# A change to a kernel

A Trainium2 kernel in raw Bass. Each change is traced through the code before it is run; then its result is given, and at the end why.

## The inputs

From the reference program:

~~~python
D_MODEL = 1024
BATCH = 1
SEQ = 128
DEPTH = 2
DEC_BATCH = 1
DEC_SEQ = 256
PAST_LEN = 128
GRID_W = 64
CHUNK = 128
Q_BLOCK = 128
SGU_GROUPS = 4
SGU_WIDTH = 256
MLA_HEADS = 4
MLA_Q_LORA = 256
MLA_KV_LORA = 128
MLA_NOPE = 64
MLA_ROPE = 32
MLA_V = 64
NA_HEADS = 4
NA_HEAD_DIM = 64
NA_WIN_ROWS = 8
NA_WIN_COLS = 16
DIFF_HEADS = 4
DIFF_QK_DIM = 64
DIFF_V_DIM = 2 * DIFF_QK_DIM
N_BRANCHES = 4
PEER_HEADS = 8
PEER_N_KEYS = 128
PEER_N_EXPERTS = PEER_N_KEYS * PEER_N_KEYS
PEER_KEY_DIM = 256
PEER_TOPK = 16
PEER_TOKEN_BLOCK = 128
ROPE_THETA = 10000.0
LN_EPS = 1e-6
NEG_BIG = -1e30
DEEPNORM_ALPHA = (2 * DEPTH) ** 0.25
DEEPNORM_BETA = (8 * DEPTH) ** -0.25
SPLITS = (SGU_WIDTH, SGU_WIDTH,
          MLA_Q_LORA, MLA_KV_LORA, MLA_ROPE,
          NA_HEADS * NA_HEAD_DIM, NA_HEADS * NA_HEAD_DIM, NA_HEADS * NA_HEAD_DIM,
          DIFF_HEADS * 2 * DIFF_QK_DIM, DIFF_HEADS * 2 * DIFF_QK_DIM, DIFF_HEADS * DIFF_V_DIM)
IN_WIDTH = sum(SPLITS)
~~~

The reference program's inputs, by name, type and shape:

~~~text
x_prompt: float32 [1, 128, 1024]
x_sample: float32 [1, 256, 1024]
cache_mla_ckv: float32 [1, 2, 128, 128]
cache_mla_krope: float32 [1, 2, 128, 32]
cache_na_k: float32 [1, 2, 128, 4, 64]
cache_na_v: float32 [1, 2, 128, 4, 64]
cache_diff_k: float32 [1, 2, 128, 4, 128]
cache_diff_v: float32 [1, 2, 128, 4, 128]
c: float32 [1, 1024]
c_ctx: float32 [1024]
w_mod: float32 [2, 1024, 6144]
b_mod: float32 [2, 6144]
w_in: float32 [2, 1024, 3232]
sgu_norm_g: float32 [2, 256]
sgu_w: float32 [2, 4, 128, 128]
sgu_b: float32 [2, 4, 128]
mla_q_norm_g: float32 [2, 256]
mla_w_uq: float32 [2, 256, 384]
mla_kv_norm_g: float32 [2, 128]
mla_w_ukv: float32 [2, 128, 512]
na_rpb: float32 [2, 4, 15, 31]
diff_lambda_q1: float32 [2, 64]
diff_lambda_k1: float32 [2, 64]
diff_lambda_q2: float32 [2, 64]
diff_lambda_k2: float32 [2, 64]
diff_norm_g: float32 [2, 128]
w_branch_a: float32 [2, 256, 1024]
w_branch_b: float32 [2, 256, 1024]
w_branch_c: float32 [2, 256, 1024]
w_branch_d: float32 [2, 512, 1024]
w_gate: float32 [2, 1024, 4096]
b_gate: float32 [2, 4096]
w_out: float32 [2, 1024, 1024]
ln1_g: float32 [2, 1024]
ln1_b: float32 [2, 1024]
peer_w_q: float32 [2, 1024, 2048]
peer_subkeys: float32 [2, 8, 2, 128, 128]
peer_u: float32 [2, 16384, 1024]
peer_v: float32 [2, 16384, 1024]
ln2_g: float32 [2, 1024]
ln2_b: float32 [2, 1024]
~~~

## The kernel

This version passes the check below. Parts that the changes do not touch are left out, as marked.

~~~python
from contextlib import ExitStack
import math
import numpy as np
import concourse.bass as bass
from concourse import mybir
F32 = mybir.dt.float32
I32 = mybir.dt.int32
U32 = mybir.dt.uint32
ALU = mybir.AluOpType
ACT = mybir.ActivationFunctionType
AX = mybir.AxisListType
P = 128
D = 1024
KD = D // P
DEPTH = 2
NT = 3
GRID_W = 64
EPS = 1e-6
ALPHA = (2 * DEPTH) ** 0.25
HEADS = 4
NOPE, ROPE, MV = 64, 32, 64
MQK = NOPE + ROPE
NA_D = 64
DQK, DV = 64, 128
PH, TOPK, NKEYS = 8, 16, 128
NEXP = NKEYS * NKEYS
KSEL = PH * TOPK
NEG_BIG = -1e30
LOWEST = -3.0e38
IN_W = 3232
AU, AV, CQ, CKV, KR, NQ, NK, NV, DQ, DK, DVO = 0, 256, 512, 768, 896, 928, 1184, 1440, 1696, 2208, 2720
C_CKV, C_KR, C_NK, C_NV, C_DK, C_DV, C_W = 0, 128, 160, 416, 672, 1184, 1696
OUT_A, OUT_B, OUT_C, OUT_D = 0, 256, 512, 768
# ... lines 34 to 36 left out
W_SLOT = 1024
W_RING = 6
TT_FIRST = [0, 3, 7, 11]
B_NQ, B_NK, B_DQ, B_DK, TT_BLOCKS = 3, 5, 7, 11, 15
TT_SRC = [[CQ, CQ + 128, CKV], [NQ, NQ + 128, NK, NK + 128],
          [DQ + 128 * i for i in range(4)], [DK + 128 * i for i in range(4)]]
TT_CACHE = {0: [(2, C_CKV)], 1: [(2, C_NK), (3, C_NK + 128)], 3: [(i, C_DK + 128 * i) for i in range(4)]}
BRANCH_K = [2, 2, 2, 4]
HEAD_LAG = 2
P_BUFS = 6
SMALL_UQ, SMALL_KV = 0, 1
S_UKV, S_SW = 0, 512
STAGES = [(0, (0,)), (0, (1, 2)), (1, (0,)), (1, (1, 2))]
LATENT, CONTEXT = (1, 3), (0, 2)
EXPERT_TILES = [(0, 0), (0, 1), (0, 2), (1, 0), (1, 1), (1, 2)]
TILE_NO = {lt: n for n, lt in enumerate(EXPERT_TILES)}
TILES = len(EXPERT_TILES)
ALL_EXPERTS = KSEL * TILES
SMALL = 8
TIGHT = (0, 3)
PAIR = 2
STEP_EXPERTS = [tuple(range(e, e + PAIR)) for e in range(0, ALL_EXPERTS, PAIR)]
ALL_STEPS = len(STEP_EXPERTS)
STEP_OF = {e: g for g, es in enumerate(STEP_EXPERTS) for e in es}
FIRST_STEP = [STEP_OF[KSEL * n] for n in range(TILES)] + [ALL_STEPS]
def done_at(tight, packed):
    out = []
    for g, es in enumerate(STEP_EXPERTS):
        n = es[0] // KSEL
        at = g + (tight if n in TIGHT else packed)
        out.append(max(at, out[-1] + (g == FIRST_STEP[n])) if out else at)
    return out
GELU_AT, WTS_AT, DIAG_AT, SUM_AT = done_at(1, 1), done_at(2, 1), done_at(3, 2), done_at(4, 2)
PLACES = SUM_AT[-1] + 1
def steps_at(when):
    out = [[] for _ in range(PLACES)]
    for p, g in enumerate(when):
        out[g].append(p)
    return out
GELU_IN, WTS_IN, DIAG_IN, SUM_IN = steps_at(GELU_AT), steps_at(WTS_AT), steps_at(DIAG_AT), steps_at(SUM_AT)
V_LAG = 6
U_SMALL, V_SMALL = 4, 7
RINGS = U_SMALL + V_SMALL
MORE = 5
PACKED = RINGS // 2 + MORE
MORE_AT = 13184
def row_slots():
    slot, use, before, uses, last = {}, {}, {}, {}, {}
    for n in range(TILES):
        for k in range(KSEL):
            e = KSEL * n + k
            if n in TIGHT:
                takes = [("u", e, k % U_SMALL, (k % U_SMALL,)), ("v", e, U_SMALL + k % V_SMALL, (U_SMALL + k % V_SMALL,))]
            else:
                c = 2 * ((k + RINGS // 2) % PACKED)
                takes = [("uv", e, RINGS + c // 2, (c, c + 1) if c < RINGS - 1 else (c + 1, c + 2))]
            for what, e, at, cells in takes:
                key = (what, e)
                slot[key] = at
                uses[at] = use[key] = uses.get(at, 0) + 1
                before[key] = [x for i, x in enumerate(last.get(c) for c in cells) if x and x not in [last.get(c) for c in cells[:i]]]
                for c in cells:
                    last[c] = key
    return slot, use, before
ROW_SLOT, ROW_USE, ROW_BEFORE = row_slots()
def rows_of_dot(e):
    return ("u" if e // KSEL in TIGHT else "uv", e)
def rows_of_sum(e):
    return ("v" if e // KSEL in TIGHT else "uv", e)
M_BANKS = 6
HEAD_GROUPS = 4
HG = PH // HEAD_GROUPS
TOPK_PIECES = 15
BEST_PIECE = 11
def spread(ap, axis, n):
    shape = list(ap.shape)
    shape[axis] = n
    return ap.broadcast_to(shape)
def heads_of(m):
    return [(i, kind, h) for kind in "BCD" for i in range(len(STAGES[m][1])) for h in range(HEADS)]
def head_step(m, w):
    heads = heads_of(m)
    scores = [("s", m, w, n) for n in range(2 if heads[w][1] == "D" else 1)] if w < len(heads) else []
    pt = [("pt", m, w - HEAD_LAG)] if 0 <= w - HEAD_LAG < len(heads) else []
    o = [("o", m, w - HEAD_LAG - 1)] if w > HEAD_LAG else []
    return scores, pt + o
def branch_items(m, b):
    ot = [("ot", m, b, k) for k in range(BRANCH_K[b])]
# ... lines 125 to 135 left out
def gates_first(m):
    return [("gate", m, 0, n) for n in range(4)]
def middle_order(m):
    heads = heads_of(m)
    per = len(heads) // 3
    for w in range(len(heads) + HEAD_LAG + 1):
# ... lines 142 to 144 left out
        if i == 0:
# ... lines 146 to 149 left out
            for n, x in enumerate(late):
                share[wait + n * (steps - wait) // len(late)].append(x)
        yield from scores
        yield from share[i]
        yield from rest
def mod_stage(l):
    return CONTEXT[l]
def modt(l, j):
    return ("modt", mod_stage(l), j, l)
def mod_by_vector(l, j):
    return l == 0 and j >= 4
def mod_items(l, parts):
    out, parts = [], list(parts)
    for n, j in enumerate(parts):
        if mod_by_vector(l, j):
            out += [("macc", mod_stage(l), j, k, l) for k in range(2)] + [modt(l, j)]
        else:
            out += [("mod", mod_stage(l), j, l)] + ([modt(l, parts[n - 1])] if n else [])
    return out if mod_by_vector(l, parts[-1]) else out + [modt(l, parts[-1])]
def stage_items(m):
    l, tiles = STAGES[m]
    T = len(tiles)
# ... lines 172 to 204 left out
    def proj(j):
        return [("proj", 1, j, i) for i in range(len(latent))]
# ... lines 207 to 221 left out
WORK = work()
PLACE = {x: n for n, x in enumerate(WORK)}
def cost(x):
    T = len(STAGES[x[1]][1])
    return {"mod": 7, "modt": 1, "macc": 6, "hT": 1, "proj": 7, "norms": 12 * T, "gate": 1.8 * T, "sgu": 1, "tt": 1,
            "mq": 2, "kv": 1, "mqt": 1, "mkt": 1, "s": 1.5, "pt": 1, "o": 1, "ot": 1, "br": 0.6 * T, "outs": 8, "gb": 1.5,
            "mix": 7, "ln1": 9, "h2T": 2, "h2": 1, "pq": 1.8 * T, "ps": 1, "topk": 12 / HEAD_GROUPS}.get(x[0], 0)
def deal(first, last, steps):
    total = sum(cost(x) for x in WORK[first:last])
    out, done, n = [], 0.0, first
    for i in range(len(steps)):
        while n < last and done < total * (i + 1) / len(steps):
            done += cost(WORK[n])
            n += 1
        out.append(n)
    return out
def schedule():
    at = [0] * PLACES
    begin = [PLACE[("begin", m)] for m in range(4)] + [len(WORK)]
    spare, start = 12, 4
    for m in CONTEXT:
        n0 = TILE_NO[(STAGES[m][0], 0)]
        lo = FIRST_STEP[n0]
        body = range(lo + (start if m else 0), FIRST_STEP[n0 + 1])
        first = begin[m + 1] if m else PLACE[("topk", m, 0, 1, 3)]
        for n in range(lo, body.start):
            at[n] = begin[m + 1]
        for n, place in zip(body, deal(first, PLACE[("topk", m + 1, 0, 0, 0)], body)):
            at[n] = place
        first, last = PLACE[("topk", m + 1, 0, 1, 2)], begin[min(m + 3, 4)]
        body = range(FIRST_STEP[n0 + 1], FIRST_STEP[n0 + (3 if m == 0 else 2)] - spare)
        for n, place in zip(body, deal(first, last, body)):
            at[n] = place
        for n in range(body.stop, min(FIRST_STEP[n0 + 3] + start, PLACES)):
            at[n] = last
    assert at == sorted(at)
    return at
def finish_items(n):
    return [("fsum", n)] + [("fg", n, q) for q in range(2)] + [("fin", n)] + [("fl", n, q) for q in range(4)]
FINISH_AT = {SUM_AT[FIRST_STEP[n + 1] - 1]: n for n in range(TILES)}
def program():
    at, g, out = schedule(), 0, []
    for place in range(len(WORK) + 1):
        while g < len(at) and at[g] <= place:
            out.append(("step", g))
            if g in FINISH_AT:
                out += finish_items(FINISH_AT[g])
            g += 1
        out += WORK[place:place + 1]
    return out
PROGRAM = program()
LATENT_SHARE = {"proj": (1, 1), "mix": (1, 1), "pq": (1, 1), "gate": (1, 1), "br": (1, 1), "ps": (1, 1), "h2": (1, 1),
                "s": (2, 3), "pt": (2, 3), "o": (2, 3), "ot": (2, 3), "tt": (2, 3), "kv": (2, 3), "mqt": (2, 3), "mkt": (2, 3)}
def vector_sums():
    at, out = schedule(), []
    for e in range(ALL_EXPERTS):
        k, place = e % KSEL, at[SUM_AT[STEP_OF[e]]]
        x = WORK[place] if place < len(WORK) else ("end", -1)
        n, of = LATENT_SHARE.get(x[0], (0, 1)) if x[1] in LATENT else (0, 1) if x[0] in ("topk", "norms", "ln1") else (1, 4)
        out.append(SMALL <= k and (k + 1) * n // of > k * n // of)
    return out
VECTOR_SUM = vector_sums()
def by_vector(e):
    return VECTOR_SUM[e]
SUM_NO, _sums = [], {True: 0, False: 0}
for _e in range(ALL_EXPERTS):
    SUM_NO.append(_sums[by_vector(_e)])
    _sums[by_vector(_e)] += 1
def sums_before(e, vector):
    return sum(by_vector(i) == vector for i in range(e))
XN_NO, _made = {}, 0
for _x in WORK:
    if _x[0] == "begin":
        for _i in range(len(STAGES[_x[1]][1])):
            _made += 1
            XN_NO["hT", _x[1], _i] = _made
    elif _x[0] == "ln1":
        _made += 1
        XN_NO["h2T", _x[1], _x[2]] = _made
EXPERT_WORK = ("step", "fsum", "fg", "fin", "fl")
FIXED_BY = {"proj": "a", "gate": "a", "sgu": "v", "mq": "v", "kv": "a", "mqt": "v", "mkt": "a", "pt": "a", "ot": "a",
            "gb": "a", "o": "v", "br": "v", "mix": "v", "fg": "a", "fl": "v"}
def evacuator(x):
    kind = x[0]
    if kind in ("hT", "h2T", "h2", "ps"):
        return "av"[x[3] % 2]
    if kind == "pq":
        return "av"[x[2] % 2]
    if kind in ("mod", "modt"):
        return "a" if x[3] else "v"
    if kind == "tt":
        return "v" if x[3] == 0 else "a"
    if kind == "s":
        i, what, h = heads_of(x[1])[x[2]]
        return "v" if what == "C" and x[1] in LATENT else "p"
    return FIXED_BY[kind]
NO_PSUM = ("begin", "macc", "norms", "outs", "ln1_rows", "ln1", "topk", "step", "fsum", "fin")
ITEMS = [x for x in PROGRAM if x[0] not in NO_PSUM]
INDEX = {x: n for n, x in enumerate(ITEMS)}
EVAC_BY = [evacuator(x) for x in ITEMS]
EVAC_COUNT = []
_seen = {"v": 0, "a": 0, "p": 0}
for _w in EVAC_BY:
    _seen[_w] += 1
    EVAC_COUNT.append(_seen[_w])
ROWS = [x[1:] for x in WORK if x[0] == "s"]
ROW_NO = {x: n for n, x in enumerate(ROWS)}
LOCAL = {x: n - ROW_NO[(x[0], 0, 0)] for n, x in enumerate(ROWS)}
D_HEADS = [x for x in ROWS if heads_of(x[0])[x[1]][1] == "D" and x[2] == 0]
C_HEADS = [x for x in ROWS if heads_of(x[0])[x[1]][1] == "C" and x[0] in LATENT]
SLOTS = []
# ... lines 333 to 352 left out
SLOT_OF = {s: n for n, s in enumerate(SLOTS)}
HEAD_SLOTS = W_RING + RINGS * D // W_SLOT
HEAD_LAST = max(n for n, s in enumerate(SLOTS) if s[1] == 0)
# ... lines 356 to 379 left out
        of = BRANCH_K[s[2]] // 2
# ... lines 381 to 386 left out
PACK = ([("mod", j, q) for j in range(12) for q in range(4)] + [("in", j, q) for j in range(7) for q in range(4)]
# ... lines 388 to 390 left out
PACK_OF = {s: n for n, s in enumerate(PACK)}
def slot_width(s):
    if s[0] == "small" and s[2] == SMALL_UQ:
        return 768
    if s[0] == "in":
        return 2 * min(512, IN_W - 512 * s[2])
    return W_SLOT
# ... lines 398 to 403 left out
        def take(n):
            at[0] += n
            return at[0] - n
        def region(o, n):
            assert o + n <= words
            return work[:, o:o + n]
# ... lines 410 to 412 left out
        self.proj = region(po, T * IN_W).rearrange("p (t n) -> p t n", t=T)
# ... lines 414 to 453 left out
        self.ln1 = region(po + D, 2 * D)
# ... lines 455 to 467 left out
M_WORDS = 25952
HEAD_BASE = 10560
def build(nc, a, outs):
    with ExitStack() as ctx:
        def sb(name, words, dt=F32):
            return ctx.enter_context(nc.sbuf_tensor(name, [P, words], dt))
        def sem(name):
            return ctx.enter_context(nc.semaphore(name))
# ... lines 476 to 490 left out
        acc = sb("acc", D)
        wdiag = sb("wdiag", SMALL * P)[:, :].rearrange("p (j n) -> p j n", j=SMALL)
        dots = sb("dots", SMALL)
        acts = sb("acts", SMALL)
        wts = sb("wts", SMALL)
        ring = sb("ring", RINGS * D)
        psum = ctx.enter_context(nc.psum_tensor("psum", [P, 8, 512], F32))
        ident = consts[:, K_ID:K_ID + P]
        ones = consts[:, K_ON:K_ON + 1]
        VIEW = [Views(work, M_WORDS, len(tiles), 0 if m else HEAD_BASE) for m, (_, tiles) in enumerate(STAGES)]
        def pair_of_rows(key):
            c = 2 * (ROW_SLOT[key] - RINGS) * D
            return ring[:, c:c + 2 * D] if c + 2 * D <= RINGS * D else work[:, MORE_AT + c - 2 * (RINGS // 2) * D:MORE_AT + c - 2 * (RINGS // 2) * D + 2 * D]
        def row(what, e):
            if e // KSEL in TIGHT:
                c = ROW_SLOT[(what, e)] * D
                return ring[:, c:c + D]
            both = pair_of_rows(("uv", e))
            return both[:, 0:D] if what == "u" else both[:, D:2 * D]
        def weights(n, width):
            p = W_PLACE[n]
            if p < W_RING:
                return wring[:, p * W_SLOT:p * W_SLOT + width]
            return ring[:, (p - W_RING) * W_SLOT:(p - W_RING) * W_SLOT + width]
        def h2_of(t):
            return h2a[:, :] if t == 0 else VIEW[LATENT[0]].h2[:, t - 1, :]
        setup_loaded, silu_done = sem("setup_loaded"), sem("silu_done")
        psum_full, dve_evac, act_evac, probs_ready = sem("psum_full"), sem("dve_evac"), sem("act_evac"), sem("probs_ready")
        w_ready = [sem(f"w_ready{i}") for i in range(HEAD_SLOTS)]
        part_used = sem("part_used")
        rows_in, cache_in, bias_in, ln1_in = (sem(n) for n in ("rows_in", "cache_in", "bias_in", "ln1_in"))
        stored, y_stored = sem("stored"), sem("y_stored")
        dve_step = sem("dve_step")
        macc_ready, xn_ready, norms_ready, new_ready, kb_ready = (
            sem(n) for n in ("macc_ready", "xn_ready", "norms_ready", "new_ready", "kb_ready"))
        cols_ready = sem("cols_ready")
        lam_in, lam_out, sq_in, sq_out, psq_in, psq_out = (sem(n) for n in ("lam_in", "lam_out", "sq_in", "sq_out", "psq_in", "psq_out"))
        negmax_ready, weights_ready = sem("negmax_ready"), sem("weights_ready")
        outs_ready, merge_done, x_ready = sem("outs_ready"), sem("merge_done"), sem("x_ready")
        best_ready, gate_exp, experts_ready = sem("best_ready"), sem("gate_exp"), sem("experts_ready")
        got = [sem(f"got{i}") for i in range(RINGS + PACKED)]
        dots_ready, gelu_ready, wts_ready, diags_made, rows_added, rows_acc = (
            sem(n) for n in ("dots_ready", "gelu_ready", "wts_ready", "diags_made", "rows_added", "rows_acc"))
        sums_ready, sums_free = sem("sums_ready"), sem("sums_free")
        def bank(name):
            return psum[:, INDEX[name] % M_BANKS, :]
        def full(eng, name):
            eng.wait_ge(psum_full, INDEX[name] + 1)
        def evacuated(eng, name):
            n = INDEX[name]
            eng.wait_ge({"v": dve_evac, "a": act_evac, "p": probs_ready}[EVAC_BY[n]], probs_count(name) if EVAC_BY[n] == "p" else EVAC_COUNT[n])
        def probs_count(name):
            return ROW_NO[name[1:]] + 1
        def all_evacuated(eng, names_):
            for who in "va":
                last = [n for n in names_ if EVAC_BY[INDEX[n]] == who]
                if last:
                    evacuated(eng, max(last, key=lambda n: INDEX[n]))
        def key_blocks(m):
            return list(range(VIEW[m].blocks))
        with nc.Block() as block:
            @block.sync
            def _(sp):
                for t in range(NT):
                    src = a["x_prompt"][0] if t == 0 else a["x_sample"][0, (t - 1) * P:t * P, :]
                    sp.dma_start(x[:, t, :], src).then_inc(setup_loaded, 16)
                sp.dma_start(consts[:, :], a["consts"]).then_inc(setup_loaded, 16)
                sp.dma_start(silu, a["cond"]).then_inc(setup_loaded, 16)
                for l in range(DEPTH):
                    sp.dma_start(cols[:, l, :], a["cols"][l]).then_inc(setup_loaded, 16)
                for n, s in enumerate(SLOTS):
                    if W_BEFORE[n] is not None:
                        before = SLOTS[W_BEFORE[n]]
                        if before in PART_NO:
                            sp.wait_ge(part_used, PART_NO[before])
                        elif before[0] == "mod" and mod_by_vector(before[2], before[3]):
                            sp.wait_ge(macc_ready, before[3] - 3)
                        else:
                            full(sp, last_item(before))
                    width = slot_width(s)
                    l, key = (s[2], (s[0],) + s[3:]) if s[0] == "mod" else (STAGES[s[1]][0], (s[0],) + s[2:])
                    sp.dma_start(weights(n, width), a["wpack"][l, PACK_OF[key], :, 0:width]).then_inc(w_ready[W_PLACE[n]], 16)
                for n, (l, t) in enumerate(EXPERT_TILES):
                    if l == DEPTH - 1:
                        sp.wait_ge(x_ready, n + 1)
                        sp.dma_start(outs[0][0] if t == 0 else outs[1][0, (t - 1) * P:t * P, :], x[:, t, :]).then_inc(y_stored, 16)
                sp.wait_ge(y_stored, 16 * NT)
                sp.wait_ge(stored, 16 * 6 * DEPTH)
            @block.tensor
            def _(pe):
                pe.wait_ge(setup_loaded, 16 * 7)
                pe.wait_ge(silu_done, 1)
                def slot(s, k):
                    n = SLOT_OF[s]
                    pe.wait_ge(w_ready[W_PLACE[n]], 16 * W_USE[n])
                    return weights(n, slot_width(s)).rearrange("p (k n) -> p k n", k=k)
                def room(name):
                    if INDEX[name] >= M_BANKS:
                        evacuated(pe, ITEMS[INDEX[name] - M_BANKS])
                    return bank(name)
                def expert_step(g):
                    for e in [e for p in SUM_IN[g] for e in STEP_EXPERTS[p] if not by_vector(e)]:
                        if e % KSEL == 0 and e:
                            pe.wait_ge(sums_free, e // KSEL)
                        pe.wait_ge(got[ROW_SLOT[rows_of_sum(e)]], 16 * ROW_USE[rows_of_sum(e)])
                        pe.wait_ge(diags_made, SUM_NO[e] + 1)
                        for q in range(2):
                            last = nc.tensor.matmul(psum[:, 6 + q, :], wdiag[:, SUM_NO[e] % SMALL, :], row("v", e)[:, 512 * q:512 * (q + 1)],
                                                    start=(e % KSEL == 0), stop=False)
                        last.then_inc(rows_added, 1)
                def expert_work(it):
                    kind, n = it[0:2]
                    if kind == "step":
                        expert_step(n)
                    elif kind == "fsum":
                        pe.wait_ge(rows_acc, sums_before(KSEL * (n + 1), True))
                        for q in range(2):
                            last = nc.tensor.matmul(psum[:, 6 + q, :], ident, acc[:, 512 * q:512 * (q + 1)], start=False, stop=True)
                        last.then_inc(sums_ready, 1)
                    elif kind in ("fg", "fl"):
# ... lines 611 to 616 left out
                        for k in range(4):
                            col = modT[l][:, 40 + 4 * q + k, c:c + 1] if kind == "fg" else cols[:, l, C_L2 + 4 * q + k:C_L2 + 4 * q + k + 1]
                            last = nc.tensor.matmul(out[:, k * P:(k + 1) * P], spread(col, 1, P), ident, start=True, stop=True)
                        last.then_inc(psum_full, 1)
                for it in PROGRAM:
# ... lines 622 to 627 left out
                    T, N = v.T, v.N
# ... lines 629 to 749 left out
                    elif kind == "kv":
# ... lines 751 to 753 left out
                        nc.tensor.matmul(out, v.TT[:, 2, b * P:(b + 1) * P], small[:, S_UKV:S_UKV + 512],
                                         start=True, stop=True).then_inc(psum_full, 1)
                    elif kind == "mqt":
                        i = it[2]
# ... lines 758 to 770 left out
                    elif kind == "s":
# ... lines 772 to 783 left out
                        else:
                            lo = 64 * n
                            q, k = v.TT[lo:lo + 64, B_DQ + h, i * P:(i + 1) * P], v.TT[lo:lo + 64, B_DK + h, 0:nk]
                        nc.tensor.matmul(out[:, 0:nk], q, k, start=True, stop=True).then_inc(psum_full, 1)
                    elif kind == "pt":
                        w = it[2]
# ... lines 790 to 838 left out
                    elif kind == "pq":
                        c = it[2]
                        out = room(it)
                        w = slot(("pq", m, c), KD)
                        for k in range(KD):
                            last = nc.tensor.matmul(out[:, 0:N], w[:, k, :], v.hT[:, k, :], start=(k == 0), stop=(k == KD - 1))
                        last.then_inc(psum_full, 1)
                    elif kind == "ps":
                        i, q = it[2:]
                        out = room(it)
                        sub = slot(("sub", m, q // 2), 8)
                        if (i, q) == (0, 0):
                            all_evacuated(pe, [("pq", m, c) for c in range(16)])
                        for n in range(4):
                            c = 4 * q + n
                            last = nc.tensor.matmul(out[:, n * P:(n + 1) * P], v.qT[:, c, i * P:(i + 1) * P], sub[:, c % 8, :], start=True, stop=True)
                        last.then_inc(psum_full, 1)
            @block.scalar
            def _(act):
                act.wait_ge(setup_loaded, 16 * 7)
                nc.scalar.activation(silu, silu, ACT.Silu).then_inc(silu_done, 1)
                def taken(ins):
                    return ins.then_inc(act_evac, 1)
                sq, psq = [0], [0]
                def square_roots(width, scale):
                    sq[0] += 1
                    act.wait_ge(sq_in, sq[0])
                    nc.scalar.activation(stat[:, 16:16 + width], stat[:, 0:width], ACT.Sqrt,
                                         bias=consts[:, K_EPS:K_EPS + 1], scale=scale).then_inc(sq_out, 1)
                def expert_step(g):
                    for p in GELU_IN[g]:
                        es = STEP_EXPERTS[p]
                        act.wait_ge(dots_ready, es[-1] + 1)
                        s = es[0] % SMALL
                        nc.scalar.activation(acts[:, s:s + len(es)], dots[:, s:s + len(es)], ACT.Gelu).then_inc(gelu_ready, 1)
                    for p in DIAG_IN[g]:
                        act.wait_ge(wts_ready, p + 1)
                        for e in STEP_EXPERTS[p]:
                            if by_vector(e):
                                continue
                            d = SUM_NO[e]
                            if d >= SMALL:
                                act.wait_ge(rows_added, d - SMALL + 1)
                            nc.scalar.activation(wdiag[:, d % SMALL, :], ident, ACT.Identity, scale=wts[:, e % SMALL:e % SMALL + 1])\
                                .then_inc(diags_made, 1)
                def expert_work(it):
                    kind, n = it[0:2]
                    if kind == "step":
                        expert_step(n)
                    elif kind == "fg":
                        q = it[2]
                        if q == 0:
                            act.wait_ge(sums_ready, n + 1)
                        full(act, it)
                        taken(nc.scalar.copy(acc[:, 512 * q:512 * (q + 1)], bank(it)))
                    elif kind == "fin":
                        psq[0] += 1
                        act.wait_ge(psq_in, psq[0])
                        nc.scalar.activation(pstat[:, 1:2], pstat[:, 0:1], ACT.Sqrt, bias=consts[:, K_EPS:K_EPS + 1]).then_inc(psq_out, 1)
                def shift_scale(it, sh, sc):
                    kind, m, i, q = it
                    l, tiles = STAGES[m]
                    c = min(tiles[0], 1)
                    full(act, it)
                    evacuated(act, modt(l, 3 if kind == "hT" else 9))
                    for k in range(4):
                        n = 4 * q + k
                        last = nc.scalar.activation(VIEW[m].hT[:, n, i * P:(i + 1) * P], bank(it)[:, k * P:(k + 1) * P], ACT.Identity,
                                                    bias=modT[l][:, sh + n, c:c + 1], scale=modT[l][:, sc + n, c:c + 1])
                    taken(last)
                for it in PROGRAM:
# ... lines 910 to 915 left out
                    T, N = v.T, v.N
# ... lines 917 to 1018 left out
                    elif kind == "ln1_rows":
                        full(act, ("ot", m, 3, 3))
                        act.dma_start(v.ln1, a["rows"][l:l + 1, R_L1G:R_W].broadcast_to([P, 2 * D])).then_inc(ln1_in, 16)
                    elif kind == "gb":
                        full(act, it)
# ... lines 1024 to 1033 left out
                    elif kind == "ps" and it[3] % 2 == 0:
                        i, q = it[2:]
                        full(act, it)
                        taken(nc.scalar.copy(v.S[i][:, 4 * q:4 * q + 4, :], bank(it).rearrange("p (c n) -> p c n", n=P)))
                    elif kind == "topk" and it[4] == BEST_PIECE:
                        t = tiles[it[2]]
                        act.wait_ge(best_ready, HEAD_GROUPS * TILE_NO[(l, t)] + it[3] + 1)
                        gt = gates[:, t * KSEL + it[3] * HG * TOPK:t * KSEL + (it[3] + 1) * HG * TOPK]
                        nc.scalar.activation(gt, gt, ACT.Exp).then_inc(gate_exp, 1)
            @block.vector
            def _(dve):
                dve.wait_ge(setup_loaded, 16 * 7)
                steps = [0]
                def step(ins):
                    steps[0] += 1
                    ins.then_inc(dve_step, 1)
                def sync():
                    dve.wait_ge(dve_step, steps[0])
                def link(ins):
                    step(ins)
                    sync()
                def taken(ins):
                    return ins.then_inc(dve_evac, 1)
                sq, psq = [0], [0]
                def roots(width):
                    sync()
                    sq[0] += 1
                    dve.sem_inc(sq_in, 1)
                    dve.wait_ge(sq_out, sq[0])
                    link(nc.vector.reciprocal(stat[:, 32:32 + width], stat[:, 16:16 + width]))
                bn = stat[:, 160:256]
                def mean_var(slot_, src, width):
                    nb = (width + 511) // 512
                    part = bn[:, 12 * (slot_ % 3):12 * (slot_ % 3) + 6 * nb]
                    for i in range(nb):
                        step(nc.vector.bn_stats(part[:, 6 * i:6 * i + 6], src[:, i * (width // nb):(i + 1) * (width // nb)]))
                    sync()
                    link(nc.vector.bn_aggr(bn[:, 36 + 2 * slot_:38 + 2 * slot_], part))
                    step(nc.vector.tensor_copy(stat[:, slot_:slot_ + 1], bn[:, 37 + 2 * slot_:38 + 2 * slot_]))
                def expert_step(g):
                    for e in [e for p in SUM_IN[g] for e in STEP_EXPERTS[p] if by_vector(e)]:
                        add_row(e)
                    if g < ALL_STEPS:
                        n = STEP_EXPERTS[g][0] // KSEL
                        l, t = EXPERT_TILES[n]
                        if g == FIRST_STEP[n]:
                            m = [n_ for n_, (l_, ts) in enumerate(STAGES) if l_ == l and t in ts][0]
                            evacuated(dve, ("h2", m, STAGES[m][1].index(t), 0))
                            evacuated(dve, ("h2", m, STAGES[m][1].index(t), 1))
                        for e in STEP_EXPERTS[g]:
                            u, key = row("u", e), rows_of_dot(e)
                            dve.wait_ge(got[ROW_SLOT[key]], 16 * ROW_USE[key])
                            nc.vector.tensor_tensor_reduce(u, u, h2_of(t), 1.0, 0.0, ALU.mult, ALU.add,
                                                           dots[:, e % SMALL:e % SMALL + 1]).then_inc(dots_ready, 1)
                    for p in WTS_IN[g]:
                        e, size = STEP_EXPERTS[p][0], len(STEP_EXPERTS[p])
                        s, tk = e % SMALL, EXPERT_TILES[e // KSEL][1] * KSEL + e % KSEL
                        dve.wait_ge(gelu_ready, p + 1)
                        if e >= SMALL:
                            dve.wait_ge(diags_made, sums_before(e - SMALL + size, False))
                        if e >= SMALL and sums_before(e - SMALL + size, True):
                            dve.wait_ge(rows_acc, sums_before(e - SMALL + size, True))
                        nc.vector.tensor_tensor(wts[:, s:s + size], acts[:, s:s + size], gates[:, tk:tk + size], ALU.mult).then_inc(wts_ready, 1)
                def add_row(e):
                    n, w, v_row = e // KSEL, wts[:, e % SMALL:e % SMALL + 1], row("v", e)
                    dve.wait_ge(wts_ready, STEP_OF[e] + 1)
                    dve.wait_ge(got[ROW_SLOT[rows_of_sum(e)]], 16 * ROW_USE[rows_of_sum(e)])
                    if SUM_NO[e] == sums_before(KSEL * n, True):
                        if n:
                            dve.wait_ge(sums_ready, n)
                        ins = nc.vector.tensor_scalar(acc[:, :], v_row, w, None, ALU.mult)
                    else:
                        dve.wait_ge(rows_acc, SUM_NO[e])
                        ins = nc.vector.scalar_tensor_tensor(out=acc[:, :], in0=v_row, scalar=w, in1=acc[:, :], op0=ALU.mult, op1=ALU.add)
                    ins.then_inc(rows_acc, 1)
                def expert_work(it):
                    kind, n = it[0:2]
# ... lines 1111 to 1115 left out
                    if kind == "fg":
# ... lines 1117 to 1119 left out
                        evacuated(dve, it)
                        link(nc.vector.tensor_tensor(psum[:, 6 + q, :], psum[:, 6 + q, :], acc[:, 512 * q:512 * (q + 1)], ALU.mult))
                        xs = x[:, t, 512 * q:512 * (q + 1)]
                        link(nc.vector.scalar_tensor_tensor(out=xs, in0=xs, scalar=ALPHA, in1=psum[:, 6 + q, :], op0=ALU.mult, op1=ALU.add))
                        if q:
                            dve.sem_inc(sums_free, 1)
                    elif kind == "fin":
                        for i in range(2):
# ... lines 1128 to 1148 left out
                def normalised(m, i, k):
                    nc.vector.tensor_scalar(VIEW[m].xn[:, i, :], x[:, STAGES[m][1][i], :], bn[:, 36 + 2 * k:37 + 2 * k], stat[:, 32 + k:33 + k],
                                            ALU.subtract, ALU.mult).then_inc(xn_ready, 1)
                def shift_scale(it, sh, sc):
                    kind, m, i, q = it
                    l, tiles = STAGES[m]
                    c = min(tiles[0], 1)
                    full(dve, it)
                    evacuated(dve, modt(l, 3 if kind == "hT" else 9))
                    for k in range(4):
                        n = 4 + k
                        last = nc.vector.tensor_scalar(VIEW[m].hT[:, n, i * P:(i + 1) * P], bank(it)[:, k * P:(k + 1) * P],
                                                       modT[l][:, sc + n, c:c + 1], modT[l][:, sh + n, c:c + 1], ALU.mult, ALU.add)
                    taken(last)
# ... lines 1163 to 1183 left out
                def rotate(dst, src, t, groups, half, kc, ks, hold):
                    cs = spread(consts[:, kc + (t - 1) * half:kc + t * half].unsqueeze(1), 1, groups)
                    sn = spread(consts[:, ks + (t - 1) * half:ks + t * half].unsqueeze(1), 1, groups)
                    x1, x2 = src[:, :, 0:half], src[:, :, half:2 * half]
                    bufs = [hold[:, i * groups * half:(i + 1) * groups * half].rearrange("p (g n) -> p g n", g=groups) for i in range(4)]
                    for b_, (u, w) in zip(bufs, [(x1, cs), (x2, sn), (x2, cs), (x1, sn)]):
                        step(nc.vector.tensor_tensor(b_, u, w, ALU.mult))
                    sync()
                    step(nc.vector.tensor_tensor(dst[:, :, 0:half], bufs[0], bufs[1], ALU.subtract))
                    return nc.vector.tensor_tensor(dst[:, :, half:2 * half], bufs[2], bufs[3], ALU.add)
                def norms(m):
                    v, (l, tiles) = VIEW[m], STAGES[m]
                    T = v.T
# ... lines 1197 to 1231 left out
                    if m in CONTEXT:
# ... lines 1233 to 1243 left out
                        link(nc.vector.tensor_scalar(rows[:, R_DG:R_DG + P], rows[:, R_DG:R_DG + P], cols[:, l, C_LI + 1:C_LI + 2], None, ALU.mult))
                def ln1(m, i):
                    v, (l, tiles) = VIEW[m], STAGES[m]
                    xt = x[:, tiles[i], :]
                    if i == 0:
                        dve.wait_ge(ln1_in, 16 * (m + 1))
                    mean_var(0, xt, D)
                    roots(1)
                    link(nc.vector.scalar_tensor_tensor(out=xt, in0=xt, scalar=bn[:, 36:37], in1=v.ln1[:, 0:D], op0=ALU.subtract, op1=ALU.mult))
                    link(nc.vector.scalar_tensor_tensor(out=xt, in0=xt, scalar=stat[:, 32:33], in1=v.ln1[:, D:2 * D], op0=ALU.mult, op1=ALU.add))
                    mean_var(0, xt, D)
                    roots(1)
                    normalised(m, i, 0)
# ... lines 1257 to 1276 left out
                def top_experts(m, i, g):
# ... lines 1278 to 1318 left out
                    link(nc.vector.tensor_scalar(selA, selA, cols[:, l, C_LO:C_LO + 1], None, ALU.add))
                    nc.vector.tensor_copy(experts[:, t * KSEL + n0:t * KSEL + n0 + HG * TOPK], selA).then_inc(experts_ready, 1)
                    dve.wait_ge(gate_exp, HEAD_GROUPS * TILE_NO[(l, t)] + g + 1)
                    link(nc.vector.tensor_reduce(stat[:, 0:HG], gt, AX.X, ALU.add))
# ... lines 1323 to 1333 left out
                for it in PROGRAM:
# ... lines 1335 to 1340 left out
                    T, N = v.T, v.N
# ... lines 1342 to 1411 left out
                    elif kind == "s":
# ... lines 1413 to 1418 left out
                        if what == "C" and m in LATENT:
# ... lines 1420 to 1426 left out
                            evacuated(dve, it)
                            nc.vector.tensor_reduce(nm, v.nbs[:, c % 2, :], AX.X, ALU.max, negate=True).then_inc(negmax_ready, 1)
                        else:
                            link(nc.vector.tensor_reduce(nm, bank(it)[:, 0:nk], AX.X, ALU.max, negate=True))
                            nc.vector.tensor_scalar(nm, nm, (MQK if what == "B" else 64) ** -0.5, None, ALU.mult).then_inc(negmax_ready, 1)
                    elif kind == "pt":
# ... lines 1433 to 1440 left out
                        if what == "D":
# ... lines 1442 to 1444 left out
                            nc.vector.scalar_tensor_tensor(out=p1, in0=p1, scalar=stat[:, 112 + r:113 + r], in1=p2,
                                                           op0=ALU.mult, op1=ALU.add).then_inc(weights_ready, 1)
                    elif kind == "o":
                        w = it[2]
# ... lines 1449 to 1474 left out
                    elif kind == "br":
# ... lines 1476 to 1478 left out
                        dst = v.merged[:, n, :] if b == 0 else v.sg[:, n % 4, :]
                        ins = nc.vector.scalar_tensor_tensor(out=dst, in0=v.sg[:, n % 4, :], scalar=1.0, in1=bank(it)[:, 0:N], op0=ALU.add, op1=ALU.mult)
                        taken(ins)
                        if b:
                            evacuated(dve, it)
                            nc.vector.tensor_tensor(v.merged[:, n, :], v.merged[:, n, :], v.sg[:, n % 4, :], ALU.add).then_inc(merge_done, 1)
                    elif kind == "mix":
                        j, i = it[2:]
                        if j == 0 and i == 0:
# ... lines 1488 to 1491 left out
                        xs = x[:, tiles[i], 512 * j:512 * (j + 1)]
                        ins = nc.vector.scalar_tensor_tensor(out=xs, in0=xs, scalar=ALPHA, in1=src, op0=ALU.mult, op1=ALU.add)
                        taken(ins)
                        evacuated(dve, it)
                    elif kind == "ln1":
                        ln1(m, it[2])
                    elif kind == "h2" and it[3] == 1:
                        full(dve, it)
                        taken(nc.vector.tensor_copy(h2_of(tiles[it[2]])[:, 512:1024], bank(it)))
                    elif kind == "pq" and it[2] % 2:
                        full(dve, it)
                        taken(nc.vector.tensor_copy(v.qT[:, it[2], :], bank(it)[:, 0:N]))
                    elif kind == "ps" and it[3] % 2:
                        i, q = it[2:]
                        full(dve, it)
                        taken(nc.vector.tensor_copy(v.S[i][:, 4 * q:4 * q + 4, :], bank(it).rearrange("p (c n) -> p c n", n=P)))
                    elif kind == "topk":
                        if it[4] == 0:
                            choosing[it[1:4]] = top_experts(*it[1:4])
                        next(choosing[it[1:4]])
            @block.gpsimd
            def _(pool):
                pool.wait_ge(setup_loaded, 16 * 7)
                def ask(what, e):
                    key = (what, e)
                    for was, b in ROW_BEFORE[key]:
                        if was == "u":
                            pool.wait_ge(dots_ready, b + 1)
                        else:
                            pool.wait_ge(rows_acc if by_vector(b) else rows_added, SUM_NO[b] + 1)
                    at = EXPERT_TILES[e // KSEL][1] * KSEL + e % KSEL
                    index = bass.IndirectOffsetOnAxis(ap=experts[:, at:at + 1], axis=0)
                    if what == "uv":
                        dst, table = pair_of_rows(key), a["peer_uv"]
                    else:
                        dst, table = row(what, e), a["peer_" + what]
                    pool.indirect_dma_start(dst, None, table, index).then_inc(got[ROW_SLOT[key]], 16)
                for n in range(TILES):
                    for k in range(KSEL):
                        e = KSEL * n + k
                        if k % (HG * TOPK) == 0:
                            pool.wait_ge(experts_ready, e // (HG * TOPK) + 1)
                        if n not in TIGHT:
                            ask("uv", e)
                            continue
                        ask("u", e)
                        if k >= V_LAG:
                            ask("v", e - V_LAG)
                    if n in TIGHT:
                        for e in range(KSEL * (n + 1) - V_LAG, KSEL * (n + 1)):
                            ask("v", e)
_OUTS = [(1, 128, 1024), (1, 256, 1024), (2, 128, 128), (2, 128, 32), (2, 128, 256), (2, 128, 256), (2, 128, 512), (2, 128, 512)]
_SHAPES = [(1, 128, 1024), (1, 256, 1024), (1, 2, 128, 128), (1, 2, 128, 32), (1, 2, 128, 4, 64), (1, 2, 128, 4, 64),
           (1, 2, 128, 4, 128), (1, 2, 128, 4, 128)]
def shape_constants():
    c = np.zeros((P, K_W), np.float32)
    c[:, K_ID:K_ID + P] = np.eye(P)
    c[:, K_ON] = 1
    col = np.arange(GRID_W)
    start = np.clip(col - 8, 0, GRID_W - 16)
    inside = (col[None] >= start[:, None]) & (col[None] < start[:, None] + 16)
    c[:, K_MA:K_MA + 256] = np.tile(np.where(inside, 0.0, NEG_BIG), (2, 4))
    c[:, K_IO:K_IO + 16] = np.arange(16)
    c[:, K_EPS] = EPS
    tok = np.arange(256)
    for half, kc, ks in ((16, K_C16, K_S16), (32, K_C32, K_S32)):
        nf = half // 2
        inv = (np.float32(10000.0) ** (-np.arange(nf, dtype=np.float32) / nf)).astype(np.float32)
        row, cc = (tok // GRID_W).astype(np.float32), (tok % GRID_W).astype(np.float32)
        ang = np.concatenate([row[:, None] * inv, cc[:, None] * inv], 1).astype(np.float32)
        for t in range(2):
            c[:, kc + t * half:kc + (t + 1) * half] = np.cos(ang[t * P:(t + 1) * P])
            c[:, ks + t * half:ks + (t + 1) * half] = np.sin(ang[t * P:(t + 1) * P])
    return c
def pack_weights(v):
    pack = np.zeros((DEPTH, len(PACK), P, W_SLOT), np.float32)
    def put(key, block):
        pack[:, PACK_OF[key], :, 0:block.shape[-1]] = block
    def rows_of(w, col, width, k0, nk):
        block = w[:, k0 * P:(k0 + nk) * P, col:col + width].reshape(DEPTH, nk, P, width)
        return block.transpose(0, 2, 1, 3).reshape(DEPTH, P, nk * width)
    for key in PACK:
        if key[0] in ("mod", "in", "out"):
            w = v[{"mod": "w_mod", "in": "w_in", "out": "w_out"}[key[0]]]
            put(key, rows_of(w, key[1] * 512, min(512, w.shape[2] - key[1] * 512), 2 * key[2], 2))
        elif key[0] == "pq":
            put(key, rows_of(v["peer_w_q"], key[1] * P, P, 0, KD))
        elif key[0] == "gate":
            put(key, rows_of(v["w_gate"], key[1] * D + key[2] * P, P, 0, KD))
        elif key[0] == "branch":
            k = BRANCH_K[key[1]]
# ... lines 1583 to 1617 left out
def kernel(**inputs):
    import concourse.bacc as _bacc
    from concourse.bass_utils import run_bass_kernel_spmd as _run
    nc = _bacc.Bacc("TRN2", target_bir_lowering=False, num_devices=1)
    arrays = {f"in_{n}": w for n, w in layouts({k: np.asarray(w) for k, w in inputs.items()}).items()}
    a = {n[3:]: nc.dram_tensor(n, w.shape, F32, kind="ExternalInput").ap() for n, w in arrays.items()}
    outs = [nc.dram_tensor(f"out_{i}", s, F32, kind="ExternalOutput").ap() for i, s in enumerate(_OUTS)]
    build(nc, a, outs)
    r = _run(nc, [arrays], core_ids=[0])
    return tuple(r.results[0][f"out_{i}"].reshape(s) for i, s in enumerate(_SHAPES))
~~~

## The check

Each version is built for the chip and then run in the instruction-level simulator with its race detector on. The run must end, and the outputs must be finite and agree with the reference within bounds. A version can fail by a data race, a semaphore race, a deadlock, NaN or inf, wrong values, a read of memory that it has not written, or a refusal by the build. The simulator fills memory that was never written with NaN and refuses most reads of bytes that still belong to an earlier tile.

## Change 1, to the kernel above

~~~diff
--- before.py
+++ after.py
@@ -75,6 +75,7 @@
     return out
 GELU_IN, WTS_IN, DIAG_IN, SUM_IN = steps_at(GELU_AT), steps_at(WTS_AT), steps_at(DIAG_AT), steps_at(SUM_AT)
 V_LAG = 6
+SUM_BEHIND = 9
 U_SMALL, V_SMALL = 4, 7
 RINGS = U_SMALL + V_SMALL
 MORE = 5
@@ -270,25 +271,25 @@
         out += WORK[place:place + 1]
     return out
 PROGRAM = program()
-LATENT_SHARE = {"proj": (1, 1), "mix": (1, 1), "pq": (1, 1), "gate": (1, 1), "br": (1, 1), "ps": (1, 1), "h2": (1, 1),
-                "s": (2, 3), "pt": (2, 3), "o": (2, 3), "ot": (2, 3), "tt": (2, 3), "kv": (2, 3), "mqt": (2, 3), "mkt": (2, 3)}
-def vector_sums():
+def acc_sums():
     at, out = schedule(), []
     for e in range(ALL_EXPERTS):
         k, place = e % KSEL, at[SUM_AT[STEP_OF[e]]]
         x = WORK[place] if place < len(WORK) else ("end", -1)
-        n, of = LATENT_SHARE.get(x[0], (0, 1)) if x[1] in LATENT else (0, 1) if x[0] in ("topk", "norms", "ln1") else (1, 4)
+        n, of = (1, 2) if e // KSEL in TIGHT else (0, 1) if x[0] in ("topk", "norms", "ln1") else (1, 4)
         out.append(SMALL <= k and (k + 1) * n // of > k * n // of)
     return out
-VECTOR_SUM = vector_sums()
-def by_vector(e):
-    return VECTOR_SUM[e]
+ACC_SUM = acc_sums()
+def in_acc(e):
+    return ACC_SUM[e]
 SUM_NO, _sums = [], {True: 0, False: 0}
 for _e in range(ALL_EXPERTS):
-    SUM_NO.append(_sums[by_vector(_e)])
-    _sums[by_vector(_e)] += 1
-def sums_before(e, vector):
-    return sum(by_vector(i) == vector for i in range(e))
+    SUM_NO.append(_sums[in_acc(_e)])
+    _sums[in_acc(_e)] += 1
+def scaled_before(e):
+    return sum(in_acc(i) and i // KSEL in TIGHT for i in range(e))
+def sums_before(e, added):
+    return sum(in_acc(i) == added for i in range(e))
 XN_NO, _made = {}, 0
 for _x in WORK:
     if _x[0] == "begin":
@@ -529,8 +530,8 @@
         outs_ready, merge_done, x_ready = sem("outs_ready"), sem("merge_done"), sem("x_ready")
         best_ready, gate_exp, experts_ready = sem("best_ready"), sem("gate_exp"), sem("experts_ready")
         got = [sem(f"got{i}") for i in range(RINGS + PACKED)]
-        dots_ready, gelu_ready, wts_ready, diags_made, rows_added, rows_acc = (
-            sem(n) for n in ("dots_ready", "gelu_ready", "wts_ready", "diags_made", "rows_added", "rows_acc"))
+        dots_ready, gelu_ready, wts_ready, diags_made, rows_scaled, rows_added, rows_acc = (
+            sem(n) for n in ("dots_ready", "gelu_ready", "wts_ready", "diags_made", "rows_scaled", "rows_added", "rows_acc"))
         sums_ready, sums_free = sem("sums_ready"), sem("sums_free")
         def bank(name):
             return psum[:, INDEX[name] % M_BANKS, :]
@@ -589,7 +590,7 @@
                         evacuated(pe, ITEMS[INDEX[name] - M_BANKS])
                     return bank(name)
                 def expert_step(g):
-                    for e in [e for p in SUM_IN[g] for e in STEP_EXPERTS[p] if not by_vector(e)]:
+                    for e in [e for p in SUM_IN[g] for e in STEP_EXPERTS[p] if not in_acc(e)]:
                         if e % KSEL == 0 and e:
                             pe.wait_ge(sums_free, e // KSEL)
                         pe.wait_ge(got[ROW_SLOT[rows_of_sum(e)]], 16 * ROW_USE[rows_of_sum(e)])
@@ -874,7 +875,12 @@
                     for p in DIAG_IN[g]:
                         act.wait_ge(wts_ready, p + 1)
                         for e in STEP_EXPERTS[p]:
-                            if by_vector(e):
+                            if in_acc(e):
+                                if e // KSEL in TIGHT:
+                                    key = rows_of_sum(e)
+                                    act.wait_ge(got[ROW_SLOT[key]], 16 * ROW_USE[key])
+                                    nc.scalar.activation(row("v", e), row("v", e), ACT.Identity, scale=wts[:, e % SMALL:e % SMALL + 1])\
+                                        .then_inc(rows_scaled, 1)
                                 continue
                             d = SUM_NO[e]
                             if d >= SMALL:
@@ -1071,7 +1077,7 @@
                     link(nc.vector.bn_aggr(bn[:, 36 + 2 * slot_:38 + 2 * slot_], part))
                     step(nc.vector.tensor_copy(stat[:, slot_:slot_ + 1], bn[:, 37 + 2 * slot_:38 + 2 * slot_]))
                 def expert_step(g):
-                    for e in [e for p in SUM_IN[g] for e in STEP_EXPERTS[p] if by_vector(e)]:
+                    for e in [e for p in SUM_IN[g] for e in STEP_EXPERTS[p] if in_acc(e) and e // KSEL not in TIGHT]:
                         add_row(e)
                     if g < ALL_STEPS:
                         n = STEP_EXPERTS[g][0] // KSEL
@@ -1091,7 +1097,9 @@
                         dve.wait_ge(gelu_ready, p + 1)
                         if e >= SMALL:
                             dve.wait_ge(diags_made, sums_before(e - SMALL + size, False))
-                        if e >= SMALL and sums_before(e - SMALL + size, True):
+                        if e >= SMALL and scaled_before(e - SMALL + size):
+                            dve.wait_ge(rows_scaled, scaled_before(e - SMALL + size))
+                        if e >= SMALL and sums_before(e - SMALL + size, True) > scaled_before(e - SMALL + size):
                             dve.wait_ge(rows_acc, sums_before(e - SMALL + size, True))
                         nc.vector.tensor_tensor(wts[:, s:s + size], acts[:, s:s + size], gates[:, tk:tk + size], ALU.mult).then_inc(wts_ready, 1)
                 def add_row(e):
@@ -1512,13 +1520,33 @@
             @block.gpsimd
             def _(pool):
                 pool.wait_ge(setup_loaded, 16 * 7)
+                sums = [e for e in range(ALL_EXPERTS) if in_acc(e) and e // KSEL in TIGHT]
+                summed = [0]
+                def add_row(e):
+                    n = e // KSEL
+                    pool.wait_ge(rows_scaled, scaled_before(e) + 1)
+                    if SUM_NO[e] == sums_before(KSEL * n, True):
+                        if n:
+                            pool.wait_ge(sums_free, n)
+                        ins = nc.gpsimd.tensor_copy(acc[:, :], row("v", e))
+                    else:
+                        pool.wait_ge(rows_acc, SUM_NO[e])
+                        ins = nc.gpsimd.tensor_tensor(acc[:, :], acc[:, :], row("v", e), ALU.add)
+                    ins.then_inc(rows_acc, 1)
+                def add_rows_before(e):
+                    while summed[0] < len(sums) and sums[summed[0]] < e:
+                        add_row(sums[summed[0]])
+                        summed[0] += 1
                 def ask(what, e):
                     key = (what, e)
+                    add_rows_before(e - SUM_BEHIND)
                     for was, b in ROW_BEFORE[key]:
+                        if was != "u" and in_acc(b) and b // KSEL in TIGHT:
+                            add_rows_before(b + 1)
                         if was == "u":
                             pool.wait_ge(dots_ready, b + 1)
                         else:
-                            pool.wait_ge(rows_acc if by_vector(b) else rows_added, SUM_NO[b] + 1)
+                            pool.wait_ge(rows_acc if in_acc(b) else rows_added, SUM_NO[b] + 1)
                     at = EXPERT_TILES[e // KSEL][1] * KSEL + e % KSEL
                     index = bass.IndirectOffsetOnAxis(ap=experts[:, at:at + 1], axis=0)
                     if what == "uv":
~~~

### Trace

1. The hunks, in order.
 - Adds `SUM_BEHIND = 9`.
 - `vector_sums`/`by_vector` become `acc_sums`/`in_acc`. Tiles 0 and 3 (`TIGHT`) take share 1/2; the others take 0 in topk, norms and ln1, else 1/4. Adds `scaled_before`.
 - New semaphore `rows_scaled`.
 - TensorE sums rows that are not `in_acc`, into PSUM banks 6 and 7.
 - ScalarE scales tight acc rows in place in `ring` and increments `rows_scaled`.
 - VectorE adds only the acc rows of tiles 1, 2, 4 and 5. Its wait before rewriting `wts` is split.
 - GpSimd gets `add_row` on `acc`, interleaved with the gathers. It increments `rows_acc` and waits on `sums_free`.

2. Selection. In a tight tile `(k + 1) // 2 > k // 2` holds for odd k, and `SMALL <= k` leaves k = 9, 11, ..., 127, which is 60 rows. Tile 0 gives `SUM_NO` 0 to 59. Could another tile get no acc row, so that `fsum` adds stale `acc`? For rows of tiles 1 and 2 the printed share can differ from the old one only for LATENT items outside topk, norms and ln1. The last rows of tile 4 and all of tile 5 fall at `at[n] = last`, with x = ("end", -1) and share 1/4, so rows exist there. The order of WORK for tiles 1 and 2 comes from `stage_items`, partly left out. The steps of tiles 1 and 2 are dealt from stage 1's topk up to `begin[3]`, which spans all of stage 2, whose items outside topk, norms and ln1 give 1/4.

3. Legality. `nc.gpsimd.tensor_copy(acc, row)` and `nc.gpsimd.tensor_tensor(acc, acc, row, ALU.add)` touch only fp32 SBUF, `[128, 1024]` each. GpSimd is barred from PSUM. The argument order matches the VectorE calls. The ScalarE operation takes `[P, 1]` `wts` as scale, the same form as the diag operation. No buffer grows.

4. Row bytes. For r = 9: the gather fills slot 4 + 9 % 7 = 6; ScalarE does `act.wait_ge(got[...])` and `act.wait_ge(wts_ready, p + 1)`, then scales in place; GpSimd does `pool.wait_ge(rows_scaled, scaled_before(9) + 1)`, i.e. 1. Could the next gather into slot 6 (v 16) land before the add has read the row? `ask` calls `add_rows_before(b + 1)` and then `pool.wait_ge(rows_acc, SUM_NO[9] + 1)`, a completion count. The `got` increment of v 16 also follows ScalarE's wait on use 2 through that chain. In a tight tile TensorE never reads an odd row from k = 9 on.

5. Consecutive GpSimd adds. The Trainium skill's GPSIMD page warns that program order is no barrier between Q7 cores. Here every non-first add has `pool.wait_ge(rows_acc, SUM_NO[e])`, so each read of `acc` follows the completed previous write.

6. Two engines increment `rows_acc`. Can a wait be met by the wrong one? Tile 0 is all GpSimd, 60 increments. VectorE's first add of tile 1 waits `sums_ready` 1, which TensorE raises after `rows_acc` >= 60. GpSimd's first add of tile 3 waits `sums_free` 3, raised by VectorE after tile 2's `fsum` had waited for all VectorE adds. Tile 4's first VectorE add waits `sums_ready` 4. The increments are totally ordered.

7. `acc` at finish. ScalarE overwrites `acc` in `fg` after `sums_ready`, so after TensorE's read. VectorE reads it, links, and at q = 1 increments `sums_free`. GpSimd's copy in tile 3 follows that. `fin` on VectorE follows `sums_free`; its body is partly left out, so any use of `acc` there cannot be settled. The printed ScalarE side of `fin` uses `pstat` and `consts`, not `acc`.

8. `wts` reuse. For e = 16, size 2, VectorE waits `diags_made` for even rows below 10 and `rows_scaled` >= `scaled_before(10)` = 1. That covers ScalarE's read of column 1 (row 9). For rows of tiles 1, 2, 4 and 5, `sums_before > scaled_before` brings the `rows_acc` wait.

9. Does the early ScalarE wait for a v row close a cycle? For r = 2s + 1 the scaling sits at place s + 3. The v row is asked right after u r + 6. That ask needs dots of r + 2 (place s + 1) and adds up to r - 4. Slot reuse needs even row r - 7 on TensorE, at place s + 1, whose diag is at place s. ScalarE's own Gelu at s + 3 needs dots to r + 4, whose u rows are already asked. VectorE's dots at s + 3 need u r + 6 too, so no later `experts_ready` is demanded. First trip, r = 9: place 7, v 9 asked after u 15, slot freed by v 2 at place 5. It advances.

10. GpSimd adds before asking u E rows up to E - 10. First trip: row 9 before u 19. Its scaling needs v 9 (after u 15) and dots to 13. Middle: row 61 before u 71 needs v 61 (after u 67) and dots to 65; u 70 is already asked.

11. From tile 3 on, `sums_before(...) > scaled_before(...)` is always true, so VectorE's weights also wait for GpSimd's `rows_acc`. Does that deadlock? Weights for pair e come at place p + 2, after dots of e + 4 and e + 5. Asking u e + 5 first performed `add_rows_before(e - 4)`, while the wait covers rows below e - 6. The adds were thus already issued, and they depend on earlier weights, gathers and dots. For e = 400, row 393 is required; it was issued before u 403, and dots of 405 precede the wait. Its `sums_free` 3 comes after place 193, well before place 202.

12. End of tile 0. Asking v 127 performs adds below 118, leaving 119 to 127. GpSimd then waits `experts_ready` 5. Steps to 63 lie before `("topk", 1, 0, 0, 0)`, and no wait up to there names the pending tile 0 adds, so VectorE reaches topk. uv 128 onwards add further rows. uv 135 (k = 7, cells 4 and 5) adds below 126, waits `rows_added` for 126, then adds 127. Row 127 is scaled at ScalarE place 66, whose Gelu needs dots to 131. Row 126 is summed at TensorE place 67, before `fsum`, and needs neither uv 135 nor dots at place 67. So `rows_acc` = 60 arrives and `fsum` proceeds.

13. End of tile 3 with the extra wait. At place 255, e = 506 needs rows below 500; u 511 already added to 501. At place 257, e = 510 needs row 503, added before uv 513. At place 258, e = 514 needs 507, added before uv 517, and dots of 517 come first. uv 519 waits for 510 and 511 at places 259 and 258, as in step 12.

14. Values: w·v is rounded, then added, in fp32, and each row is counted once, in PSUM or `acc`. No printed line still names `by_vector`.

15. Weighing: no fault follows from the printed lines. The riskiest new access is GpSimd's add into `acc` between a row's in-place scaling and its next gather. It is closed by `pool.wait_ge(rows_scaled, ...)` before and `pool.wait_ge(rows_acc if in_acc(b) ...)` after. The tile 3 entry into `acc` is closed by `pool.wait_ge(sums_free, n)`, with the unseen body of `fin` as the remaining doubt. The forecast is that the version passes.

Verdict before the run: it passes the check (chance of passing: 82 in 100).

### Result

The version passed the check.

## Why change 1 passed

A near version deadlocked:

~~~text
DeadlockException: Deadlock detected!
simulate(): machine quiescent with 18 timeline(s) still parked — deadlock:
  Core 0: ACT waits for DVE, DVE waits for PL, PL waits for ACT.
  Core 0: ACT is stuck at I-10059 (Activation, kernel.py:874): dots_ready (Sem172) is 128 and must be >= 130. DVE I-26401 (ISA, kernel.py:1092) would add 1, but comes 1 instruction after I-15527, where DVE is stuck; 639 more instructions would add to it.
  Core 0: DVE is stuck at I-15527 (CustomDveAnt, kernel.py:1092): got16 (Sem167) is 0 and must be >= 16. PL I-22784 (DMACopy, kernel.py:1553) would add 16, but comes 5 instructions after I-22776, where PL is stuck; 51 more instructions would add to it.
[cut]
~~~

From that version to this one:

~~~diff
--- before.py
+++ after.py
@@ -1540,5 +1540,8 @@
                 def ask(what, e):
                     key = (what, e)
+                    add_rows_before(e - SUM_BEHIND)
                     for was, b in ROW_BEFORE[key]:
+                        if was != "u" and in_acc(b) and b // KSEL in TIGHT:
+                            add_rows_before(b + 1)
                         if was == "u":
                             pool.wait_ge(dots_ready, b + 1)
@@ -1560,5 +1563,4 @@
                             ask("uv", e)
                             continue
-                        add_rows_before(e - SUM_BEHIND)
                         ask("u", e)
                         if k >= V_LAG:
@@ -1566,7 +1568,5 @@
                     if n in TIGHT:
                         for e in range(KSEL * (n + 1) - V_LAG, KSEL * (n + 1)):
-                            add_rows_before(e + V_LAG - SUM_BEHIND)
                             ask("v", e)
-                        add_rows_before(KSEL * (n + 1))
 _OUTS = [(1, 128, 1024), (1, 256, 1024), (2, 128, 128), (2, 128, 32), (2, 128, 256), (2, 128, 256), (2, 128, 512), (2, 128, 512)]
 _SHAPES = [(1, 128, 1024), (1, 256, 1024), (1, 2, 128, 128), (1, 2, 128, 32), (1, 2, 128, 4, 64), (1, 2, 128, 4, 64),
~~~

The place most likely to break is the tile boundary, because the GpSimd queue both adds scaled rows and gathers the rows that ScalarE needs before it can scale. Step 64 (experts 128, 129) has its Gelu at place 65, ahead of the scaling of row 125 there and of row 127 at place 66.

The near version called `add_rows_before(KSEL * (n + 1))` after tile 0, before any gather of tile 1. The message shows the cycle. ACT has `dots_ready` 128 and needs 130. DVE waits on got16, which is the slot of uv 128 (11 + 5). The DMACopy that would raise it comes after the instruction where PL is stuck, likely the `rows_scaled` wait for row 125.

The passing code drops that flush and puts `add_rows_before(e - SUM_BEHIND)` inside `ask`. Asking uv 128 then demands only adds below 119, and its cells 11 and 12 have no earlier user. Row 125 is demanded at uv 135 (135 - 9 = 126). Row 127 is demanded in the same ask by `add_rows_before(b + 1)`, since cell 5 held v 127. By then the gathers up to uv 134 are issued, so ScalarE can pass both Gelus.

The deciding rule comes from the code and the message: a queue must not wait for a result that needs its own later gather.

On a chip. No chip run of this version is shown, and a pass in the simulator leaves that open.

The trace in hindsight. The forecast was right. Step 12 decided it: it followed the end of tile 0 through uv 135 and showed that row 127 is scaled without it. These two statements are false. Step 12, "adds below 118, leaving 119 to 127": v 126 reuses the slot of v 119, so its ask already adds 119, and the odd rows 121 to 127 remain. Step 8, "waits `diags_made` for even rows below 10": `sums_before(10, False)` is 9, for rows 0 to 8, odd ones included. Neither alters the finding. The pass settles step 7's doubt about the left-out body of `fin` for the simulator; step 2 also rested on left-out work order.

To carry over. When adds are moved onto the queue that issues gathers, check at each tile boundary that no add waits for a scaling that sits behind a Gelu whose rows that queue has yet to gather.
